# A change to a kernel

A Trainium2 kernel in Tile. Each change is traced through the code before it is run; then its result is given, and at the end why.

## The inputs

From the reference program:

~~~python
D_MODEL = 1024
BATCH = 1
SEQ = 256
DEPTH = 2
HEAD_DIM = 64
ROPE_THETA = 10000.0
EPS = 1e-6
Q_BLOCK = 128
A_HEADS = 4
MOBA_BLOCK = 256
MOBA_TOPK = 3
B_HEADS = 8
B_KV_HEADS = 2
WINDOW = 128
C_HEADS = 4
C_HALF = HEAD_DIM // 2
N_BRANCH = 3
D_FF = 2816
CONV_W = 3
A_W = A_HEADS * HEAD_DIM
B_QW = B_HEADS * HEAD_DIM
B_KVW = B_KV_HEADS * HEAD_DIM
C_W = C_HEADS * HEAD_DIM
IN_SIZES = (A_W, A_W, A_W, B_QW, B_KVW, B_KVW, C_W, C_W, C_W, N_BRANCH * D_MODEL)
IN_COLS = sum(IN_SIZES)
SPLIT_POINTS = tuple(np.cumsum(IN_SIZES)[:-1].tolist())
RWKV_HEADS = 8
RWKV_HEAD_DIM = 64
RWKV_WIDTH = RWKV_HEADS * RWKV_HEAD_DIM
DECAY_LORA = 64
AAA_LORA = 64
GATE_LORA = 128
RWKV_GN_EPS = 64e-5
RWKV_COLS = 3 * RWKV_WIDTH + DECAY_LORA + AAA_LORA + GATE_LORA
CONF_WIDTH = 256
CONF_CONV_WIDTH = 31
CONF_COLS = 2 * CONF_WIDTH
SHORT_WIDTH = 256
SHORT_CONV_WIDTH = 3
SHORT_COLS = 3 * SHORT_WIDTH
N_BRANCHES = 3
GATE_COLS = N_BRANCHES * D_MODEL
N_EXPERTS = 8
TOP_K = 2
def setup_inputs(seed=0):
    out = dict(first_inputs(seed))
    for name, value in second_inputs(seed + 1).items():
        if name != "x":
            out[name + "_2"] = value
    return out
def setup_inputs(seed=0):
    import zlib
    import numpy as np
    out = dict(_drawn_inputs(seed))
    spreads = {}
    factors = {'qn_a': 7.883,
     'kn_a': 8.0,
     'qn_b': 8.0,
     'kn_b': 8.0,
     'sinks': 7.046,
     'qn_c': 3.396,
     'kn_c': 3.256,
     'subln': 3.274,
     'conv_b': 4.725,
     'rwkv_w2_2': 8.0,
     'rwkv_a0_2': 5.546,
     'rwkv_k_k_2': 43.535,
     'rwkv_k_a_2': 7.489,
     'rwkv_ln_g_2': 30.483,
     'rwkv_ln_b_2': 29.517,
     'conf_dw_b_2': 5.206,
     'conf_ln_g_2': 21.696,
     'conf_ln_b_2': 23.408}
    for name, (base, spread) in spreads.items():
        noise = np.random.default_rng([zlib.crc32(name.encode()), seed]).standard_normal(out[name].shape)
        drawn = base * np.exp(spread * noise) if base else spread * noise
        out[name] = __import__('jax').numpy.asarray(drawn.astype(out[name].dtype))
    for name, factor in factors.items():
        out[name] = (out[name] * factor).astype(out[name].dtype)
    return out
~~~

## The kernel

This version passes the check below. Parts that the changes do not touch are left out, as marked.

~~~python
import math
from contextlib import ExitStack
import numpy as np
import concourse.bass as bass
import concourse.tile as tile
from concourse import mybir
from concourse._compat import with_exitstack
F32 = mybir.dt.float32
F32R = mybir.dt.float32r
I32 = mybir.dt.int32
AF = mybir.ActivationFunctionType
ALU = mybir.AluOpType
AX = mybir.AxisListType
PSUM = bass.MemoryType.PSUM
T = 256
D = 1024
FF = 2816
NEG = -1.0e30
RAW_BUFS = 3
TG_BUFS = 4
R2_BUFS = 39
S2_BUFS = 15
B4_BUFS = 7
M2_BUFS = 13
HL_BUFS = 3
ALPHA = (2.0 * 2) ** 0.25
DECAY_C = math.exp(-0.5)
BC1 = {}
_o = 0
for _n, _s in (("qn_a", 64), ("kn_a", 64), ("qn_b", 64), ("kn_b", 64), ("qn_c", 32), ("kn_c", 32),
               ("sinks", 8), ("lam_q1", 32), ("lam_k1", 32), ("lam_q2", 32), ("lam_k2", 32), ("subln", 64)):
    BC1[_n] = (_o, _o + _s)
    _o += _s
# ... lines 34 to 38 left out
for _n, _s in (("mu", 14), ("w0", 4), ("a0", 4), ("k_k", 4), ("k_a", 4), ("r_k", 4), ("ln_g", 4), ("ln_b", 4),
               ("dw", 62), ("dw_b", 2), ("cln_g", 2), ("cln_b", 2), ("sdw", 6)):
    COL2[_n] = (_o, _o + _s)
    _o += _s
COL2_N = _o
CST = {}
# ... lines 45 to 50 left out
CST_N = _o
def constants():
    c = np.zeros((128, CST_N), np.float32)
    def put(n, a):
        lo, hi = CST[n]
        c[:, lo:hi] = a
# ... lines 57 to 71 left out
    for b in (1, 2, 4, 8, 16, 32):
        rb, cb = s // b, t // b
        lev.append((rb % 2 == 1) & (cb == rb - 1))
    put("lev", np.concatenate(lev, 1))
    rb, cb = s, t
# ... lines 77 to 88 left out
    for dim in (64, 32):
# ... lines 90 to 92 left out
        cs, sn = np.cos(ang), np.sin(ang)
        rope.append(np.stack([np.concatenate([cs, cs], 1), np.concatenate([-sn, sn], 1)], 1))
    r = np.concatenate(rope, 2).reshape(2, 128, 2 * 96).transpose(1, 0, 2)
    return c, masks, bs.reshape(4, 256), np.ascontiguousarray(r, dtype=np.float32)
def units(w, kt, cols):
    k, n = w.shape[-2:]
    lead = w.shape[:-2]
    a = w.reshape(lead + (k // (128 * kt), kt, 128, n // cols, cols))
    nl = len(lead)
    a = a.transpose(tuple(range(nl)) + (nl + 3, nl, nl + 2, nl + 1, nl + 4))
    return np.ascontiguousarray(a).reshape(lead + (-1, 128, kt * cols))
def colvec(v):
    return np.ascontiguousarray(v.reshape(-1, 128).T)
QB_PERM = [0, 4, 1, 5, 2, 6, 3, 7]
def prep(inp):
# ... lines 108 to 117 left out
    wpb = a["w_pb"].reshape(2, 8, 64, D)[:, QB_PERM].reshape(2, 512, D)
    wp = units(np.concatenate([a["w_pa"], wpb, a["w_pc"]], 1), 8, 256)
    wo = units(a["w_out"], 2, 1024)
    wu = a["w_up"].reshape(2, D, 2, 22, 128).transpose(0, 1, 3, 2, 4).reshape(2, D, 2 * FF)
    wu = units(wu, 8, 256)
    wd = units(a["w_down"], 2, 1024)
    o["w1"] = np.concatenate(u + [g.reshape(2, 12, 128, 2048), wp, wo, wu, wd], 1)
    bc = [a[n][:, QB_PERM] if n == "sinks" else a[n] for n in BC1]
    o["bc1"] = np.concatenate(bc, 1)
# ... lines 127 to 134 left out
    g = units(wi[:, :, 3072:], 8, 256).reshape(2, 3, 4, 128, 2048).transpose(0, 2, 1, 3, 4)
    wp = units(np.concatenate([a["conf_w_o_2"], a["short_w_o_2"], a["rwkv_w_o_2"]], 1), 8, 256)
    wo = units(a["w_out_2"], 2, 1024)
    o["w2"] = np.concatenate([f, g.reshape(2, 12, 128, 2048), wp, wo], 1)
    gu = np.stack([a["ffn_w_gate_2"][0].reshape(D, 22, 128), a["ffn_w_up_2"][0].reshape(D, 22, 128)], 2)
    o["wf"] = np.concatenate([units(gu.reshape(D, 2 * FF), 8, 256), units(a["ffn_w_down_2"][0], 2, 1024)], 0)
    mg, mu_ = a["moe_w_gate_2"][0], a["moe_w_up_2"][0]
    blk = []
    for w in (mg, mu_):
        m = units(w[:, :, :2560], 4, 512).reshape(8, 5, 2, 128, 2048)
        t = units(w[:, :, 2560:], 8, 256)
        blk.append((m, t))
    main = np.stack([blk[0][0], blk[1][0]], 2).reshape(8, 20, 128, 2048)
    tail = np.concatenate([blk[0][1], blk[1][1]], 1)
# ... lines 149 to 155 left out
    for i in range(2):
        c = [colvec(a["rwkv_mu_2"][i])]
        for n in ("w0", "a0", "k_k", "k_a", "r_k", "ln_g", "ln_b"):
            c.append(colvec(a[f"rwkv_{n}_2"][i].reshape(-1)))
        c.append(a["conf_dw_2"][i].reshape(31, 2, 128).transpose(2, 1, 0).reshape(128, 62))
        for n in ("dw_b", "ln_g", "ln_b"):
            c.append(colvec(a[f"conf_{n}_2"][i]))
        c.append(a["short_dw_2"][i].reshape(3, 2, 128).transpose(2, 1, 0).reshape(128, 6))
        cols.append(np.concatenate(c, 1))
    o["col2"] = np.stack(cols)
    o["bc2"] = np.stack([a["ln1_g_2"], a["ln1_b_2"], a["ln2_g_2"], a["ln2_b_2"]], 1)
# ... lines 167 to 169 left out
class Kern:
    def __init__(self, ctx, tc, aps):
        self.tc, self.nc, self.a = tc, tc.nc, aps
        nc = self.nc
        E = ctx.enter_context
        self.cp = E(tc.tile_pool(name="cp", bufs=1))
        self.dp = E(tc.tile_pool(name="dp", bufs=1, space=bass.MemoryType.DRAM))
        self.nwp = 0
        self.mp = E(tc.tile_pool(name="mp", bufs=1))
        self.ps = E(tc.tile_pool(name="ps", bufs=1, space=PSUM))
        self.cst = self.cp.tile([128, CST_N], F32, name="cst")
        nc.gpsimd.dma_start(self.cst, aps["cst"])
        self.eps = {}
    def weights(self, ctx, raw, hl):
        self.wp = ctx.enter_context(self.tc.tile_pool(name="wp%d" % self.nwp, bufs=1))
        self.nwp += 1
        self.raw_bufs, self.hl_bufs = raw, hl
    def c(self, n):
        lo, hi = CST[n]
        return self.cst[:, lo:hi]
    def acc(self, shape, nm="acc"):
        return self.ps.tile(shape, F32, name="acc", bufs=4)
    def mmt(self, shape):
        return self.ps.tile(shape, F32, name="mm", bufs=2)
    def trt(self, shape):
        return self.ps.tile(shape, F32, name="tr", bufs=2)
    def unit(self, src, halves=(0, 1)):
        nc = self.nc
        raw = self.wp.tile([128, 2048], F32, name="wraw", bufs=self.raw_bufs)
        sl = slice(1024 * halves[0], 1024 * halves[-1] + 1024)
        nc.sync.dma_start(raw[:, sl], src[:, sl])
        hl = {}
        for n in halves:
            s = slice(1024 * n, 1024 * n + 1024)
            h = self.wp.tile([128, 1024], F32R, name="wh", bufs=self.hl_bufs)
            l = self.wp.tile([128, 1024], F32R, name="wl", bufs=self.hl_bufs)
            nc.scalar.activation(h, raw[:, s], AF.Copy)
            nc.vector.tensor_tensor(l, raw[:, s], h.bitcast(F32), op=ALU.subtract)
            hl[n] = (h, l)
        def get(c0, n):
            h, l = hl[c0 // 1024]
            c0 %= 1024
            return h[:, c0:c0 + n], l[:, c0:c0 + n]
        return get
    def mm3(self, out, st, mv, start, stop):
        nc = self.nc
        nc.tensor.matmul(out, st[0], mv[0], start=start, stop=False)
        nc.tensor.matmul(out, st[0], mv[1], start=False, stop=False)
        nc.tensor.matmul(out, st[1], mv[0], start=False, stop=stop)
    def split(self, h, l, src, scale=None):
        nc = self.nc
        if scale is None:
            nc.scalar.activation(h, src, AF.Copy)
            nc.vector.tensor_tensor(l, src, h.bitcast(F32), op=ALU.subtract)
        elif isinstance(scale, float):
            nc.scalar.activation(h, src, AF.Copy, scale=scale)
            nc.vector.scalar_tensor_tensor(l, src, scale, h.bitcast(F32), op0=ALU.mult, op1=ALU.subtract)
        else:
            nc.scalar.activation(h, src, AF.Identity, scale=scale)
            nc.vector.scalar_tensor_tensor(l, src, scale, h.bitcast(F32), op0=ALU.mult, op1=ALU.subtract)
    def rsq(self, ss, n, eps, name):
        nc = self.nc
        shp = list(ss.shape)
        big = shp[-1] > 16
        name, nb = ("big", 1) if big else (name, 2)
        v = self.mp.tile(shp, F32, name=name + "_v", bufs=nb)
        s = self.mp.tile(shp, F32, name=name + "_s", bufs=nb)
        r = self.mp.tile(shp, F32, name=name + "_r", bufs=nb)
        nc.vector.tensor_scalar(v, ss, 1.0 / n, eps, op0=ALU.mult, op1=ALU.add)
        nc.scalar.activation(s, v, AF.Sqrt)
        nc.vector.reciprocal(r, s)
        nc.vector.tensor_tensor(s, r, r, op=ALU.mult)
        nc.vector.tensor_tensor(s, s, v, op=ALU.mult)
        nc.vector.tensor_scalar(s, s, -0.5, 1.5, op0=ALU.mult, op1=ALU.add)
        nc.vector.tensor_tensor(r, r, s, op=ALU.mult)
        return r
    def transpose_x(self, src, gain=None):
        nc = self.nc
        h = self.mp.tile([128, 8, T], F32R, name="xTh", bufs=1)
        l = self.mp.tile([128, 8, T], F32R, name="xTl", bufs=1)
        for k2 in range(4):
            p = self.trt([128, 2, 2, 128])
            for k in range(2):
                for a in range(2):
                    nc.tensor.transpose(p[:, k, a, :], src[a, k2 // 2][:, (2 * (k2 % 2) + k) * 128:(2 * (k2 % 2) + k + 1) * 128],
                                        self.c("ident"))
            if gain is None:
                self.split(h[:, 2 * k2:2 * k2 + 2, :], l[:, 2 * k2:2 * k2 + 2, :], p.rearrange("p k a t -> p k (a t)"))
            else:
                for k in range(2):
                    kk = 2 * k2 + k
                    self.split(h[:, kk, :], l[:, kk, :], p[:, k].rearrange("p a t -> p (a t)"), gain[:, kk:kk + 1])
        return h, l
    def rms_T(self, x, gain):
        nc = self.nc
        s4 = self.mp.tile([128, 4], F32, name="ss4", bufs=2)
# ... lines 266 to 269 left out
        ss = self.mp.tile([128, 2], F32, name="ss", bufs=2)
# ... lines 271 to 278 left out
    def s2(self):
        return self.mp.tile([128, 512], F32, name="s2", bufs=S2_BUFS)
    def s2v(self):
        return self.s2().rearrange("p (a b) -> p a b", a=2)
    def load_x(self):
        self.x = {}
        for a in range(2):
            for h in range(2):
                self.x[a, h] = self.s2()
                self.nc.sync.dma_start(self.x[a, h], self.a["x"][a * 128:a * 128 + 128, h * 512:h * 512 + 512])
    def ws(self, out, u, xT, kts, col, cols=256, k0=0):
        for n, k in enumerate(kts):
            self.mm3(out, u(k * cols + col, 128), (xT[0][:, k0 + n], xT[1][:, k0 + n]),
                     n == 0, n == len(kts) - 1)
    def tgt(self):
        return self.gp.tile([128, 2, T], F32, name="tg", bufs=self.tg_bufs)
    def gate(self, src):
        u = self.unit(src)
        tg = self.tgt()
        p = self.mmt([128, 2, T])
        for m in range(2):
            self.ws(p[:, m], u, self.xT, range(8), m * 128)
        self.nc.scalar.activation(tg, p, AF.Tanh, scale=0.5)
        return tg
    def merge(self, m, u, yT, k0, kn, tg, acc=True):
        nc = self.nc
        p = self.trt([128, 2, T])
        for f in range(2):
            self.ws(p[:, f], u, yT, range(k0, k0 + kn), f * 128)
        nc.vector.scalar_tensor_tensor(tg, tg, 1.0, p, op0=ALU.add, op1=ALU.mult)
        if m is None:
            return tg
        nc.vector.tensor_tensor(m, m, tg, op=ALU.add)
        return m
    def w_out(self, srcs, ms):
        accs = [self.acc([128, 512]) for _ in range(4)]
        for j, s in enumerate(srcs):
            m = ms(j)
            mh, ml = self.hl_pair()
            self.split(mh, ml, m, 0.5)
            self.xs_unit(accs, self.unit(s), (mh, ml), j == 0, j == len(srcs) - 1)
        return accs
    def xs_unit(self, accs, u, xT, first, last):
        for k in range(2):
            for a in range(2):
                for hf in range(2):
                    ts = slice(a * 128, a * 128 + 128)
                    self.mm3(accs[2 * a + hf], (xT[0][:, k, ts], xT[1][:, k, ts]), u(k * 1024 + hf * 512, 512),
                             first and k == 0, last and k == 1)
    def norm_rope(self, ps, a, nh, d, ct, st, dst):
# ... lines 329 to 332 left out
        ss = self.ap_.tile([128, 16], F32, name="hss", bufs=2)
# ... lines 334 to 340 left out
        hh = nh // g
        t2 = sq
        v4 = lambda z, lo, hi: z[:, :n].rearrange("p (g h d) -> p g h d", g=g, d=d)[:, :, :, lo:hi]
        bc = lambda z, lo, hi: z[:, :, None, lo:hi].to_broadcast([128, g, hh, hi - lo])
        nc.vector.tensor_tensor(v4(dst, 0, d), v4(xn, 0, d), bc(ct, 0, d), op=ALU.mult)
        nc.vector.tensor_tensor(v4(t2, 0, d // 2), v4(xn, d // 2, d), bc(st, 0, d // 2), op=ALU.mult)
        nc.vector.tensor_tensor(v4(t2, d // 2, d), v4(xn, 0, d // 2), bc(st, d // 2, d), op=ALU.mult)
        nc.vector.tensor_tensor(dst[:, :n], dst[:, :n], t2[:, :n], op=ALU.add)
    def rope_tabs(self, bc):
        nc = self.nc
        rp = self.ap_.tile([128, 2, 2 * 96], F32, name="rope", bufs=1)
        nc.gpsimd.dma_start(rp, self.a["rope"])
        tabs = {}
        for nm, d, gl in (("a", 64, ("qn_a", "kn_a")), ("b", 64, ("qn_b",)), ("bk", 64, ("kn_b",)),
                          ("c", 32, ("qn_c", "kn_c"))):
            ct = self.ap_.tile([128, 2, len(gl), d], F32, name="ct" + nm, bufs=1)
            st = self.ap_.tile([128, 2, len(gl), d], F32, name="st" + nm, bufs=1)
            tab = rp.rearrange("p a (s e) -> p a s e", s=2)
            o = 0 if d == 64 else 64
            for gi, g in enumerate(gl):
# ... lines 361 to 369 left out
    def heads4(self, heads, masks, scale, sink=None):
        nc = self.nc
        mx = self.ap_.tile([128, 4, 2], F32, name="mx", bufs=2)
        nb = self.ap_.tile([128, 4, 2], F32, name="nb", bufs=2)
        den = self.ap_.tile([128, 4, 2], F32, name="den", bufs=2)
        r = self.ap_.tile([128, 4, 2], F32, name="rden", bufs=2)
        P = self.ap_.tile([128, 4, 384], F32, name="P", bufs=2)
        for h, (q, k) in enumerate(heads):
# ... lines 378 to 380 left out
            for t, sl in enumerate((slice(0, 128), slice(128, 384))):
                nc.vector.tensor_tensor_reduce(P[:, h, sl], s[:, sl], masks[:, sl], 1.0, NEG, op0=ALU.add, op1=ALU.max,
                                               accum_out=mx[:, h, t:t + 1])
        if sink is None:
            nc.vector.tensor_scalar(nb, mx, -scale, None, op0=ALU.mult)
        else:
            sk = sink[:, :, None].to_broadcast([128, 4, 2])
            nc.vector.scalar_tensor_tensor(nb, mx, scale, sk, op0=ALU.mult, op1=ALU.max)
            nc.vector.tensor_scalar(nb, nb, -1.0, None, op0=ALU.mult)
        for h in range(4):
            for t, sl in enumerate((slice(0, 128), slice(128, 384))):
                nc.scalar.activation(P[:, h, sl], P[:, h, sl], AF.Exp, scale=scale, bias=nb[:, h, t:t + 1],
                                     accum_out=den[:, h, t:t + 1])
        if sink is not None:
            es = self.ap_.tile([128, 4, 2], F32, name="es", bufs=2)
# ... lines 396 to 400 left out
    def pT(self, p, eng):
        nc = self.nc
        t = self.trt([128, 3, 128])
        for b in range(3):
            nc.tensor.transpose(t[:, b, :], p[:, b * 128:(b + 1) * 128], self.c("ident"))
        o = self.ap_.tile([128, 3, 128], F32, name="pT", bufs=3)
        if eng:
            nc.scalar.activation(o, t, AF.Copy)
        else:
            nc.vector.tensor_copy(o, t)
        return o
    def attn_layer(self, i):
        nc, a_ = self.nc, self.a
        w = a_["w1"]
        ctx = ExitStack()
        with ctx:
            self.weights(ctx, 3, 4)
            self.ap_ = ctx.enter_context(self.tc.tile_pool(name="ap%d" % i, bufs=1))
            self.gp, self.tg_bufs = self.ap_, 12
            col = self.ap_.tile([128, COL1_N], F32, name="col1", bufs=1)
            nc.gpsimd.dma_start(col, a_["col1"][i])
            bc = self.ap_.tile([128, BC1_N], F32, name="bc1", bufs=1)
            nc.gpsimd.dma_start(bc, a_["bc1"][i:i + 1].to_broadcast([128, BC1_N]))
            B = lambda n: bc[:, BC1[n][0]:BC1[n][1]]
            tabs = self.rope_tabs(bc)
            masks = self.ap_.tile([128, 2, 384], F32, name="masks", bufs=1)
            nc.gpsimd.dma_start(masks, a_["masks"])
            lp = self.ap_.tile([128, 2, 32], F32, name="lp", bufs=1)
            l2 = self.ap_.tile([128, 2], F32, name="l2", bufs=1)
            nlam = self.ap_.tile([128, 1], F32, name="nlam", bufs=1)
# ... lines 431 to 437 left out
            sg = self.ap_.tile([128, 64], F32, name="sg", bufs=1)
# ... lines 439 to 441 left out
            V = self.ap_.tile([128, 2, 640], F32, name="V", bufs=1)
            QA = self.ap_.tile([128, 5, T], F32, name="Q", bufs=2)
            QB = self.ap_.tile([128, 5, T], F32, name="Q", bufs=2)
            QC = self.ap_.tile([128, 5, T], F32, name="Q", bufs=2)
            def to_T(src, nb, dst, b0, a):
                p = self.trt([128, nb, 128])
                for b in range(nb):
                    nc.tensor.transpose(p[:, b], src[:, b * 128:(b + 1) * 128], self.c("ident"))
                nc.scalar.activation(dst[:, b0:b0 + nb, a * 128:(a + 1) * 128], p, AF.Copy)
            for g in range(4):
                us = [self.unit(w[i, 2 * g + kh]) for kh in range(2)]
# ... lines 453 to 478 left out
            yh = self.ap_.tile([128, 8, T], F32R, name="yTh", bufs=1)
            yl = self.ap_.tile([128, 8, T], F32R, name="yTl", bufs=1)
            self.yT = (yh, yl)
            def hd(Q, qb, kb, base, n):
                return Q[base:base + n, qb, :], Q[base:base + n, kb, :]
            def plain(heads, mk, scale, sink, vcols, kt0):
                P, r = self.heads4(heads, masks[:, mk], scale, sink)
                for t, sl in enumerate((slice(0, 128), slice(128, 384))):
                    nc.vector.tensor_tensor(P[:, :, sl], P[:, :, sl],
# ... lines 488 to 505 left out
            for hp in range(2):
                P, r = self.heads4([hd(QC, hp, 2 + hp, 32 * c, 32) for c in range(4)], masks[:, 0],
                                   32 ** -0.5, None)
                rl = self.ap_.tile([128, 4, 2], F32, name="rl", bufs=2)
# ... lines 510 to 525 left out
            ss = self.ap_.tile([128, 8], F32, name="ycs", bufs=1)
# ... lines 527 to 536 left out
            self.split(yh[:, 6:8], yl[:, 6:8], p.rearrange("p b a t -> p b (a t)"))
            tg = [[self.gate(w[i, 9 + 3 * j + b]) for b in range(3)] for j in range(4)]
            def merged(j):
                u = self.unit(w[i, 21 + j])
                m = None
                for b, (k0, kn) in enumerate(((0, 2), (2, 4), (6, 2))):
                    m = self.merge(m, u, tuple(z[:, k0:k0 + kn] for z in self.yT), k0, kn, tg[j][b])
                return m
            self.hl_pair = lambda: [self.ap_.tile([128, 2, T], F32R, name=n, bufs=1) for n in ("mh", "ml")]
            accs = self.w_out([w[i, 25 + j] for j in range(4)], merged)
            for a in range(2):
                for hf in range(2):
                    nc.vector.tensor_tensor(self.x[a, hf], self.x[a, hf], accs[2 * a + hf], op=ALU.add)
    def mlp_layer(self, i):
        nc, a_ = self.nc, self.a
        w = a_["w1"]
        ctx = ExitStack()
        self.weights(ctx, 4, 7)
        fp = ctx.enter_context(self.tc.tile_pool(name="fp%d" % i, bufs=1))
        col = fp.tile([128, COL1_N], F32, name="col1", bufs=1)
        nc.gpsimd.dma_start(col, a_["col1"][i])
        cw = col[:, COL1["conv_w"][0]:COL1["conv_w"][1]]
        cb = col[:, COL1["conv_b"][0]:COL1["conv_b"][1]]
        with ctx:
            xT = self.rms_T(self.x, col[:, COL1["mlp_norm"][0]:COL1["mlp_norm"][1]])
            accs = [self.acc([128, 512]) for _ in range(4)]
            for j in range(22):
# ... lines 564 to 568 left out
                for m in range(2):
                    f = 2 * j + m
                    nc.scalar.activation(y[:, m], p[:, m], AF.Identity, scale=cw[:, 88 + f:89 + f], bias=cb[:, f:f + 1])
                    for s in (1, 2):
                        nc.vector.scalar_tensor_tensor(y[:, m, s:], p[:, m, :T - s],
                                                       cw[:, (2 - s) * 44 + f:(2 - s) * 44 + f + 1], y[:, m, s:],
                                                       op0=ALU.mult, op1=ALU.add)
                if j % 2 == 0:
                    gt = (fp.tile([128, 2, T], F32R, name="gh", bufs=2), fp.tile([128, 2, T], F32R, name="gl", bufs=2))
# ... lines 578 to 584 left out
    def glu(self, fp, g, v, gh, gl):
        nc = self.nc
        n = g.shape[-1]
        th = fp.tile([128, n], F32, name="th", bufs=2)
        nc.scalar.activation(th, g, AF.Tanh, scale=0.5)
        nc.vector.scalar_tensor_tensor(th, th, 1.0, g, op0=ALU.add, op1=ALU.mult)
        nc.vector.scalar_tensor_tensor(th, th, 0.5, v, op0=ALU.mult, op1=ALU.mult)
        self.split(gh, gl, th)
    def fm_pair(self, u, xT):
        p = self.mmt([128, 2, T])
        for m in range(2):
            self.ws(p[:, m], u, xT, range(8), m * 128)
        return p
    def conv_fm(self, dst, src, taps, n, bias=None):
        nc = self.nc
        if bias is None:
            nc.scalar.activation(dst, src, AF.Identity, scale=taps[:, n - 1:n])
        else:
            nc.scalar.activation(dst, src, AF.Identity, scale=taps[:, n - 1:n], bias=bias)
        for s in range(1, n):
            nc.vector.scalar_tensor_tensor(dst[:, s:], src[:, :T - s], taps[:, n - 1 - s:n - s], dst[:, s:],
                                           op0=ALU.mult, op1=ALU.add)
    def hybrid_layer(self, i):
        nc, a_ = self.nc, self.a
        w = a_["w2"]
        ctx = ExitStack()
        with ctx:
            self.weights(ctx, 2, 3)
            rp = self.rp = ctx.enter_context(self.tc.tile_pool(name="rp%d" % i, bufs=1))
            self.gp, self.tg_bufs = rp, 14
            col = rp.tile([128, COL2_N], F32, name="col2", bufs=1)
            nc.gpsimd.dma_start(col, a_["col2"][i])
            C = lambda n: col[:, COL2[n][0]:COL2[n][1]]
            lora = rp.tile([128, 2, 512], F32, name="lora", bufs=1)
            nc.gpsimd.dma_start(lora, a_["lora"][i].rearrange("p (s n) -> p s n", s=2))
            bsel = rp.tile([4, 2, 128], F32, name="bsel", bufs=1)
            nc.gpsimd.dma_start(bsel, a_["bsel"].rearrange("p (f m) -> p f m", f=2))
            hc = rp.tile([128, 14 + 8 + 8 + 62 + 4], F32, name="hc", bufs=1)
            om, hw0, ha0 = hc[:, 0:14], hc[:, 14:18], hc[:, 18:22]
            hka, oka, dwh = hc[:, 22:26], hc[:, 26:30], hc[:, 30:92]
            hlg, hlb = hc[:, 92:94], hc[:, 94:96]
            V = nc.vector
# ... lines 627 to 630 left out
            V.tensor_scalar(oka, C("k_a"), -0.5, 1.0, op0=ALU.mult, op1=ALU.add)
            V.tensor_scalar(dwh, C("dw"), 0.5, None, op0=ALU.mult)
            V.tensor_scalar(hlg, C("cln_g"), 0.5, None, op0=ALU.mult)
            V.tensor_scalar(hlb, C("cln_b"), 0.5, None, op0=ALU.mult)
            rst = rp.tile([128, 512], F32, name="rst", bufs=1)
# ... lines 636 to 638 left out
            spill = self.dp.tile([128, 4, 512], F32, name="spill", bufs=1)
# ... lines 640 to 642 left out
            ytiles = lambda: (rp.tile([128, 4, T], F32R, name="yTh", bufs=1), rp.tile([128, 4, T], F32R, name="yTl", bufs=1))
            yT2 = yh, yl = ytiles()
            def shifted(p, f0, dst):
                for m in range(2):
                    f = f0 + m
                    nc.scalar.activation(dst[:, m], p[:, m], AF.Identity, scale=om[:, f:f + 1])
                    V.scalar_tensor_tensor(dst[:, m, 1:], p[:, m, :T - 1], C("mu")[:, f:f + 1], dst[:, m, 1:],
                                           op0=ALU.mult, op1=ALU.add)
            pq = self.s2v()
            shifted(self.fm_pair(self.unit(w[i, 0]), xT), 12, pq)
            nc.scalar.activation(pq[0:64, 0], pq[0:64, 0], AF.Tanh)
            nc.scalar.activation(pq[:, 1], pq[:, 1], AF.Tanh, scale=0.5)
            V.tensor_scalar(pq[:, 1], pq[:, 1], 1.0, 0.5, op0=ALU.add, op1=ALU.mult)
            finals = []
            for g in range(2):
                tl = []
                for n, f0 in ((1, 4), (2, 0), (3, 8)):
                    t = rp.tile([128, 2, T], F32, name="krv"[n - 1] + "t", bufs=1)
                    shifted(self.fm_pair(self.unit(w[i, 3 * g + n]), xT), f0 + 2 * g, t)
                    tl.append(t)
                finals.append(self.rwkv_group(g, ytiles, tl[1], tl[0], tl[2], pq, lora, bsel, rst, C, hw0, ha0, hka, oka))
            th = self.tgt()
            p = self.fm_pair(self.unit(w[i, 7]), xT)
            nc.scalar.activation(th, p, AF.Tanh, scale=0.5)
            p = self.fm_pair(self.unit(w[i, 8]), xT)
            u = self.tgt()
            V.scalar_tensor_tensor(u, th, 1.0, p, op0=ALU.add, op1=ALU.mult)
            cv = self.tgt()
            for m in range(2):
                self.conv_fm(cv[:, m], u[:, m], dwh[:, 31 * m:31 * m + 31], 31, C("dw_b")[:, m:m + 1])
            gc = self.tgt()
            nc.scalar.activation(gc, self.fm_pair(self.unit(w[i, 9]), xT), AF.Copy)
            p = self.fm_pair(self.unit(w[i, 10]), xT)
            q = self.tgt()
            V.tensor_tensor(q, gc, p, op=ALU.mult)
            sy = self.tgt()
            for m in range(2):
                self.conv_fm(sy[:, m], q[:, m], C("sdw")[:, 3 * m:3 * m + 3], 3)
            p = self.fm_pair(self.unit(w[i, 11]), xT)
            V.tensor_tensor(sy, sy, p, op=ALU.mult)
            self.split(yh[:, 2:4], yl[:, 2:4], sy)
            mu = self.trt([128, T])
            for m in range(2):
                nc.tensor.matmul(mu, self.c("ones"), cv[:, m], start=m == 0, stop=m == 1)
            d = self.tgt()
            for m in range(2):
                V.scalar_tensor_tensor(d[:, m], mu, -1.0 / 256, cv[:, m], op0=ALU.mult, op1=ALU.add)
            sq = self.tgt()
            nc.scalar.activation(sq, d, AF.Square)
            vr = self.trt([128, T])
            for m in range(2):
                nc.tensor.matmul(vr, self.c("ones"), sq[:, m], start=m == 0, stop=m == 1)
            r = self.rsq(vr, 256, 1e-5, "cf")
            V.tensor_tensor(d, d, r[:, None, :].to_broadcast([128, 2, T]), op=ALU.mult)
            th = self.tgt()
            z = self.tgt()
            for m in range(2):
                nc.scalar.activation(th[:, m], d[:, m], AF.Tanh, scale=hlg[:, m:m + 1], bias=hlb[:, m:m + 1])
                nc.scalar.activation(z[:, m], d[:, m], AF.Identity, scale=C("cln_g")[:, m:m + 1],
                                     bias=C("cln_b")[:, m:m + 1])
            V.scalar_tensor_tensor(z, th, 1.0, z, op0=ALU.add, op1=ALU.mult)
            self.split(yh[:, 0:2], yl[:, 0:2], z, 0.5)
            ms, tg0 = [], []
            for j in range(4):
                tg0.append(self.gate(w[i, 12 + 3 * j]))
                t1, t2 = [self.gate(w[i, 13 + 3 * j + b]) for b in range(2)]
                u = self.unit(w[i, 24 + j], (0,))
                m = self.merge(None, u, tuple(z[:, 0:2] for z in yT2), 0, 2, t1)
                ms.append(self.merge(m, u, tuple(z[:, 2:4] for z in yT2), 2, 2, t2))
            for fin in finals:
                fin()
            def merged(j):
                u = self.unit(w[i, 24 + j], (1,))
                return self.merge(ms[j], u, self.yT, 4, 4, tg0[j])
            self.hl_pair = lambda: [rp.tile([128, 2, T], F32R, name="m2", bufs=M2_BUFS) for n in range(2)]
            accs = self.w_out([w[i, 28 + j] for j in range(4)], merged)
            for n, k in enumerate(self.x):
                self.x[k] = self.s2()
                nc.gpsimd.dma_start(self.x[k], spill[:, n])
        self.post_ln(i, 0, accs)
    def rwkv_group(self, g, ytiles, r, k, v, pq, lora, bsel, rst, C, hw0, ha0, hka, oka):
        nc, V, rp = self.nc, self.nc.vector, self.rp
        HF = (slice(0, 64), slice(64, 128))
        fc = lambda z: z.rearrange("p f (c t) -> p (f c) t", t=64)
        big = lambda n: rp.tile([128, 8, 128], F32, name="b4", bufs=B4_BUFS)
        med = lambda n: rp.tile([128, 8, 64], F32, name="m2", bufs=M2_BUFS)
        def lo(sl, x):
            p = self.acc([128, 2, T])
            for m in range(2):
                f = 2 * g + m
                nc.tensor.matmul(p[:, m], lora[sl, x, f * 128:(f + 1) * 128], pq[sl, x], start=True, stop=True)
            return p
        F = range(2 * g, 2 * g + 2)
        p = lo(slice(0, 64), 0)
        tz = self.s2v()
        for m, f in enumerate(F):
            nc.scalar.activation(tz[:, m], p[:, m], AF.Tanh, scale=0.5, bias=hw0[:, f:f + 1])
        p = lo(slice(64, 128), 0)
        ta = self.s2v()
        for m, f in enumerate(F):
            nc.scalar.activation(ta[:, m], p[:, m], AF.Tanh, scale=0.5, bias=ha0[:, f:f + 1])
        V.tensor_scalar(tz, tz, 1.0, -0.5 * DECAY_C, op0=ALU.add, op1=ALU.mult)
        L = self.s2v()
# ... lines 746 to 748 left out
        nc.scalar.activation(Pi, L, AF.Exp)
        nc.scalar.activation(Pv, L, AF.Exp, scale=-1.0)
        PC = rp.tile([128, 8, 1], F32, name="PC", bufs=2)
        V.tensor_copy(PC, fc(Pi)[:, :, 63:64])
# ... lines 753 to 758 left out
        rn = rp.tile([4, T], F32, name="rn", bufs=1)
        t8 = rp.tile([4, T], F32, name="t8", bufs=1)
# ... lines 761 to 771 left out
        for m, f in enumerate(F):
            nc.scalar.activation(kp[:, m], ta[:, m], AF.Identity, scale=hka[:, f:f + 1], bias=oka[:, f:f + 1])
        V.tensor_tensor(kp, kp, k, op=ALU.mult)
        V.scalar_tensor_tensor(ta, ta, 1.0, kk, op0=ALU.add, op1=ALU.mult)
        BE, KR = big("BE"), big("KR")
# ... lines 777 to 789 left out
        MN = []
        for h, sl in enumerate(HF):
            mn = big("MN%d" % h)
            for q in range(2):
                p = self.acc([128, 4, 128])
                for c in range(4):
                    nc.tensor.matmul(p[:, c], BE[sl, 4 * q + c], KR[sl, 4 * q + c], start=True, stop=True)
                V.tensor_tensor(mn[:, 4 * q:4 * q + 4], p, mk[:, None, :].to_broadcast([128, 4, 128]), op=ALU.mult)
            MN.append(mn)
        ident = self.c("ident")
        BT = big("BT")
# ... lines 801 to 811 left out
        SV = [med("SV%d" % h) for h in range(2)]
# ... lines 813 to 819 left out
        eye = self.c("eye2")
        b8 = lambda z: z[:, None, :].to_broadcast([128, 8, 64])
        Ti, TT = med("Ti"), med("TT")
        def tiles(out, lhs, rhs):
            for c in range(8):
                for h, sl in enumerate(HF):
                    nc.tensor.matmul(out[sl, c], lhs(h, sl, c), rhs(h, sl, c), start=True, stop=True)
# ... lines 827 to 829 left out
        p = self.acc([128, 8, 64])
        tiles(p, lambda h, sl, c: MN[h][sl, c, 0:64], lambda h, sl, c: eye[sl])
        V.tensor_tensor(Ti, p, b8(lev[:, 0]), op=ALU.mult)
        V.tensor_tensor(Ti, Ti, b8(eye), op=ALU.add)
        for l in range(1, 6):
            p = self.acc([128, 8, 64])
            tiles(p, lambda h, sl, c: MN[h][sl, c, 0:64], lambda h, sl, c: Ti[sl, c])
            X = med("X")
            V.tensor_tensor(X, p, b8(lev[:, l]), op=ALU.mult)
            p2 = self.acc([128, 8, 64])
            if l < 5:
                p = self.acc([128, 8, 64])
                tiles(p, lambda h, sl, c: TT[sl, c], lambda h, sl, c: X[sl, c])
            tiles(p2, lambda h, sl, c: X[sl, c], lambda h, sl, c: TT[sl, c])
            if l < 5:
                V.tensor_tensor(Ti, Ti, p, op=ALU.add)
            V.tensor_tensor(TT, TT, p2, op=ALU.add)
        KT = med("KT")
        p = self.acc([128, 8, 64])
        tiles(p, lambda h, sl, c: Kt[sl, c], lambda h, sl, c: TT[sl, c])
        nc.scalar.activation(KT, p, AF.Copy)
        W = med("W")
# ... lines 852 to 858 left out
        S = None
        cf = lambda z, c: z.rearrange("p (f c) t -> p f c t", f=2)[:, :, c]
        for c in range(4):
            p = self.acc([128, 2, 64])
# ... lines 863 to 870 left out
            if c < 3:
# ... lines 872 to 875 left out
                Sn = rp.tile([128, 2, 64], F32, name="S", bufs=3)
# ... lines 877 to 890 left out
            if c < 3:
                S = Sn
# ... lines 893 to 900 left out
        for m, f in enumerate(F):
            nc.scalar.activation(ob[:, m], ob[:, m], AF.Identity, scale=C("ln_g")[:, f:f + 1], bias=C("ln_b")[:, f:f + 1])
        V.tensor_tensor(ob, ob, bv, op=ALU.add)
        V.tensor_tensor(ob, ob, lo(slice(0, 128), 1), op=ALU.mult)
        def final():
            if g == 0:
                self.yT = ytiles()
            self.split(self.yT[0][:, 2 * g:2 * g + 2], self.yT[1][:, 2 * g:2 * g + 2], ob)
        return final
    def head_sum(self, sq):
        s = self.trt([4, T])
        sel = self.c("sel4").rearrange("p (f h) -> p f h", f=2)
        for m in range(2):
            self.nc.tensor.matmul(s, sel[:, m], sq[:, m], start=m == 0, stop=m == 1)
        return s
    def head_bcast(self, bsel, r):
        p = self.acc([128, 2, T])
        for m in range(2):
            self.nc.tensor.matmul(p[:, m], bsel[:, m], r, start=True, stop=True)
        return p
    def post_ln(self, i, n, accs):
# ... lines 922 to 930 left out
        mv = mp.tile([128, 2, 2], F32, name="mv", bufs=2)
        for a in range(2):
            st = mp.tile([128, 2, 6], F32, name="bnst", bufs=2)
            for hf in range(2):
                if accs is not None:
                    V.scalar_tensor_tensor(x[a, hf], x[a, hf], ALPHA, accs[2 * a + hf], op0=ALU.mult, op1=ALU.add)
                V.bn_stats(st[:, hf], x[a, hf])
# ... lines 938 to 940 left out
            for hf in range(2):
                xv = x[a, hf]
                V.scalar_tensor_tensor(xv, xv, mv[:, a, 0:1], gb[0, hf], op0=ALU.subtract, op1=ALU.mult)
                V.scalar_tensor_tensor(xv, xv, r[:, a:a + 1], gb[1, hf], op0=ALU.mult, op1=ALU.add)
    def ffn_layer(self, i):
        nc = self.nc
        w = self.a["wf"]
        ctx = ExitStack()
        with ctx:
            self.weights(ctx, 4, 7)
            fp = ctx.enter_context(self.tc.tile_pool(name="ff", bufs=1))
            xT = self.transpose_x(self.x)
            accs = [self.acc([128, 512]) for _ in range(4)]
            for j in range(22):
                p = self.fm_pair(self.unit(w[j]), xT)
                if j % 2 == 0:
                    gt = (fp.tile([128, 2, T], F32R, name="gh", bufs=2), fp.tile([128, 2, T], F32R, name="gl", bufs=2))
                self.glu(fp, p[:, 0], p[:, 1], gt[0][:, j % 2], gt[1][:, j % 2])
                if j % 2 == 1:
                    self.xs_unit(accs, self.unit(w[22 + j // 2]), gt, j == 1, j == 21)
        self.post_ln(i, 1, accs)
    def moe_layer(self, i):
        nc, V, a_ = self.nc, self.nc.vector, self.a
        w = a_["wm"]
        x = self.x
        xp = x
        xT = self.transpose_x(xp)
        ctx = ExitStack()
        with ctx:
            self.weights(ctx, 4, 4)
            ep = self.ep = ctx.enter_context(self.tc.tile_pool(name="ep", bufs=1))
            t_ = lambda shape, n, dt=F32, b=1: ep.tile(shape, dt, name=n, bufs=b)
            rr = t_([128, 8, 8], "rr")
            nc.gpsimd.dma_start(rr, a_["router"].rearrange("p (k e) -> p k e", k=8))
            rh, rl = t_([128, 8, 8], "rh", F32R), t_([128, 8, 8], "rl", F32R)
            self.split(rh, rl, rr)
            lg = t_([128, 2, 8], "lg")
            p = self.trt([128, 2, 8])
            for a in range(2):
# ... lines 980 to 1023 left out
            xh = self.mp.tile([128, 2, D], F32R, name="xTh", bufs=1)
            xl = self.mp.tile([128, 2, D], F32R, name="xTl", bufs=1)
            for a in range(2):
                for h in range(2):
                    sl = slice(h * 512, h * 512 + 512)
                    self.split(xh[:, a, sl], xl[:, a, sl], xp[a, h])
                    nc.scalar.activation(xp[a, h], xp[a, h], AF.Copy, scale=ALPHA)
            regs = [nc.values_load(cnt[0:1, e:e + 1], min_val=0, max_val=T) for e in range(8)]
            for e in range(8):
# ... lines 1033 to 1037 left out
    def r2(self, *shape):
        t = self.ep.tile([128, 512], F32R, name="r2", bufs=R2_BUFS)
        if len(shape) == 2:
            return t.rearrange("p (a b) -> p a b", a=shape[0])
        return t
    def expert(self, e, w, xs, pos, We, xp, nb):
# ... lines 1044 to 1046 left out
        for b in range(nb):
            d = ep.tile([128, 2, 128], F32R, name="Dm", bufs=3)
            for a in range(2):
                V.tensor_scalar(d[:, a], self.c("iota"), pos[b][:, a, e:e + 1], None, op0=ALU.is_equal)
            Dm.append(d)
            p = self.trt([128, 2, 128])
            for a in range(2):
                nc.tensor.transpose(p[:, a], d[:, a].bitcast(F32), self.c("ident"))
            t = ep.tile([128, 2, 128], F32R, name="Et", bufs=3)
            nc.scalar.activation(t, p, AF.Copy)
            Et.append(t)
        xg = [[], []]
        kp = 4 // nb
# ... lines 1060 to 1071 left out
        GT = []
# ... lines 1073 to 1099 left out
        py = [[self.mmt([128, 512]) if b == 0 else self.acc([128, 512]) for hf in range(2)] for b in range(nb)]
# ... lines 1101 to 1122 left out
    def block2(self, layers, nof=False):
        for i in layers:
            self.hybrid_layer(i)
            if nof:
                return
            if i == 0:
                self.ffn_layer(i)
            else:
                self.moe_layer(i)
    def store_x(self, out):
        for (a, h), t in self.x.items():
            self.nc.sync.dma_start(out[a * 128:a * 128 + 128, h * 512:h * 512 + 512], t)
    def block1(self, layers):
        for i in layers:
            self.attn_layer(i)
            self.mlp_layer(i)
@with_exitstack
def tile_kernel(ctx, tc, aps, out, b1=(0, 1), b2=(0, 1), nof=False):
    k = Kern(ctx, tc, aps)
    k.load_x()
    k.block1(b1)
    k.block2(b2, nof)
    k.store_x(out)
def kernel(**inputs):
    import concourse.bacc as _bacc
    from concourse.bass_utils import run_bass_kernel_spmd as _run
    arrays = prep(inputs)
    nc = _bacc.Bacc("TRN2", target_bir_lowering=False, num_devices=1)
    aps = {n: nc.dram_tensor(f"in_{n}_dram", v.shape, mybir.dt.from_np(v.dtype), kind="ExternalInput").ap()
           for n, v in arrays.items()}
    out = nc.dram_tensor("out_0_dram", (T, D), F32, kind="ExternalOutput").ap()
    with tile.TileContext(nc) as tc:
        tile_kernel(tc, aps, out)
    r = _run(nc, [{f"in_{n}_dram": v for n, v in arrays.items()}], core_ids=[0])
    return r.results[0]["out_0_dram"].reshape(1, T, D)
~~~

## The check

Each version is built for the chip and then run in the instruction-level simulator with its race detector on. The run must end, and the outputs must be finite and agree with the reference within bounds. A version can fail by a data race, a semaphore race, a deadlock, NaN or inf, wrong values, a read of memory that it has not written, or a refusal by the build. The simulator fills memory that was never written with NaN and refuses most reads of bytes that still belong to an earlier tile. Tile gives a tile its slot at its first write; tiles of one tag take their slots in the order in which the code first writes them, while other ready work may be reordered; a deadlock over slots is found when the kernel is built.

## Change 1, to the kernel above

~~~diff
--- before.py
+++ after.py
@@ -21,6 +21,7 @@
 R2_BUFS = 39
 S2_BUFS = 15
 B4_BUFS = 7
+NG1 = 1
 M2_BUFS = 13
 HL_BUFS = 3
 ALPHA = (2.0 * 2) ** 0.25
@@ -667,9 +668,6 @@
             p = self.fm_pair(self.unit(w[i, 8]), xT)
             u = self.tgt()
             V.scalar_tensor_tensor(u, th, 1.0, p, op0=ALU.add, op1=ALU.mult)
-            cv = self.tgt()
-            for m in range(2):
-                self.conv_fm(cv[:, m], u[:, m], dwh[:, 31 * m:31 * m + 31], 31, C("dw_b")[:, m:m + 1])
             gc = self.tgt()
             nc.scalar.activation(gc, self.fm_pair(self.unit(w[i, 9]), xT), AF.Copy)
             p = self.fm_pair(self.unit(w[i, 10]), xT)
@@ -681,6 +679,11 @@
             p = self.fm_pair(self.unit(w[i, 11]), xT)
             V.tensor_tensor(sy, sy, p, op=ALU.mult)
             self.split(yh[:, 2:4], yl[:, 2:4], sy)
+            tg = [[self.gate(w[i, 12 + 3 * j + b]) for b in range(3)] for j in range(NG1)]
+            cv = self.tgt()
+            for m in range(2):
+                self.conv_fm(cv[:, m], u[:, m], dwh[:, 31 * m:31 * m + 31], 31, C("dw_b")[:, m:m + 1])
+            tg += [[self.gate(w[i, 12 + 3 * j + b]) for b in range(3)] for j in range(NG1, 4)]
             mu = self.trt([128, T])
             for m in range(2):
                 nc.tensor.matmul(mu, self.c("ones"), cv[:, m], start=m == 0, stop=m == 1)
@@ -702,18 +705,16 @@
                                      bias=C("cln_b")[:, m:m + 1])
             V.scalar_tensor_tensor(z, th, 1.0, z, op0=ALU.add, op1=ALU.mult)
             self.split(yh[:, 0:2], yl[:, 0:2], z, 0.5)
-            ms, tg0 = [], []
+            ms = []
             for j in range(4):
-                tg0.append(self.gate(w[i, 12 + 3 * j]))
-                t1, t2 = [self.gate(w[i, 13 + 3 * j + b]) for b in range(2)]
                 u = self.unit(w[i, 24 + j], (0,))
-                m = self.merge(None, u, tuple(z[:, 0:2] for z in yT2), 0, 2, t1)
-                ms.append(self.merge(m, u, tuple(z[:, 2:4] for z in yT2), 2, 2, t2))
+                m = self.merge(None, u, tuple(z[:, 0:2] for z in yT2), 0, 2, tg[j][1])
+                ms.append(self.merge(m, u, tuple(z[:, 2:4] for z in yT2), 2, 2, tg[j][2]))
             for fin in finals:
                 fin()
             def merged(j):
                 u = self.unit(w[i, 24 + j], (1,))
-                return self.merge(ms[j], u, self.yT, 4, 4, tg0[j])
+                return self.merge(ms[j], u, self.yT, 4, 4, tg[j][0])
             self.hl_pair = lambda: [rp.tile([128, 2, T], F32R, name="m2", bufs=M2_BUFS) for n in range(2)]
             accs = self.w_out([w[i, 28 + j] for j in range(4)], merged)
             for n, k in enumerate(self.x):
~~~

### Trace

**Step 1. The hunks in order.**
- Hunk 1 adds the module constant `NG1 = 1`. It is not a buffer count.
- Hunk 2 removes the `cv = self.tgt()` and `conv_fm` lines from between `u` and `gc`.
- Hunk 3 adds, after the split into `yh[:, 2:4]`, three gates (j = 0), then `cv` with its two 31-tap convolutions, then nine gates (j = 1..3). It touches tag `tg` in pool `rp`, PSUM tag `mm`, and tags `wraw`, `wh`, `wl`.
- Hunk 4 removes the gate calls from the merge loop, which now reads `tg[j][1]` and `tg[j][2]`. `merged` reads `tg[j][0]`.

**Step 2. Names and indices.** `NG1` is read in `range(NG1)` and `range(NG1, 4)`, giving j = 0, then 1, 2, 3. The unit index is `12 + 3 * j + b`: 12, 13, 14 for j = 0, 18, 19, 20 for j = 2, and 21, 22, 23 for j = 3. The old indices were `12 + 3 * j` and `13 + 3 * j + b`, the same set. The old `t1` is b = 0 in `13 + 3*j + b`, so it equals `tg[j][1]`. `t2` equals `tg[j][2]`, and `tg0[j]` equals `tg[j][0]`. `dwh`, `C("dw_b")` and `u` exist before the moved convolution. The arithmetic is unchanged, so no wrong value comes from the mapping.

**Step 3. Does `u` survive until the moved `conv_fm`?** `u` is a `tg` tile read by `conv_fm(cv[:, m], u[:, m], ...)`. Tile releases a tile only after all its accessors, and between `u` and `cv` only `gc`, `q`, `sy` and three gates are first written. With `th` and `u` that is eight tiles before `cv`, below 14. `u` keeps its slot. Closed.

**Step 4. PSUM and weights for the gates.** Each `gate` takes `p = self.mmt([128, 2, T])`, 2 KiB per partition, one bank, with two slots. Its only reader is the Tanh activation into `tg`. The weight tiles are consumed by the split and the matmuls. For the first trip (unit 12), a middle trip (unit 18) and the last (unit 23), each release depends only on the split, the matmuls and that Tanh, so these tags advance as long as the Tanh can obtain a `tg` slot. The operands are the same kinds as before: a ScalarE read of PSUM and write to SBUF, and VectorE convolution from SBUF. No engine rule is newly met. The question moves to tag `tg`.

**Step 5. Slots of tag `tg` in this layer.** `self.gp, self.tg_bufs = rp, 14` fixes 14 slots, and the diff does not raise that. In first-write order:
1. `th`
2. `u`
3. `gc`
4. `q`
5. `sy`
6. to 8. gates `tg[0][0..2]`
9. `cv`
10. to 18. gates `tg[1..3][0..2]`
19. `d`
20. `sq`
21. second `th`
22. `z`

Numbers 1 to 14 fill empty slots. Number 15 can use the first `th`, which ended with the write of `u`. Number 16 can use `u`, finished after `conv_fm`. Number 17 can use `gc`, read by `q`. Number 18 can use `q`, read by the `sy` convolution. Each of these ends without depending on a later `tg` tile. Closed through 18.

**Step 6. `d`.** Tile 19 can use the slot of `sy`, whose last reader is `self.split(yh[:, 2:4], yl[:, 2:4], sy)`. That is earlier and independent. Live at this point: 12 gates, `cv` and `d`, which is 14. All slots are full.

**Step 7. `sq`.** Is a slot free? `cv` is last read by `V.scalar_tensor_tensor(d[:, m], mu, -1.0 / 256, cv[:, m], ...)`, so after `d` is complete its slot returns to the free pool. `sq` can take it if slots come from any released tile. Live: 12 gates, `d`, `sq` = 14. If slots instead had to rotate strictly, tile 20 would wait on tile 6, `tg[0][0]`, which fails already. The looser reading is followed further.

**Step 8. Second `th`.** `sq` is last read by the `vr` matmuls, so its slot is released. `th[:, 0]` is then written from `d[:, 0]`. Live: 12 gates, `d`, `th` = 14.

**Step 9. `z`.** The next write is `nc.scalar.activation(z[:, m], d[:, m], AF.Identity, ...)` for m = 0. It needs a fifteenth tile. Can `d` be gone? No: this instruction reads `d[:, 0]`, and m = 1 reads `d[:, 1]`. Can `th` be gone? No: `V.scalar_tensor_tensor(z, th, 1.0, z, ...)` reads it after `z` is written, and `th[:, 1]` is still to be written. One of the 12 gates would have to end first.

**Step 10. Can any gate end before `z`?**
- `tg[j][1]`: its merge uses `yT2[:, 0:2]`, produced by `self.split(yh[:, 0:2], yl[:, 0:2], z, 0.5)`. It depends on `z`, and is also kept as `ms[j]`.
- `tg[j][2]`: its last reader is `nc.vector.tensor_tensor(m, m, tg, op=ALU.add)` with m = `tg[j][1]`, which must first be merged from `z`.
- `tg[j][0]`: its last access is the same addition inside `merged(j)`, onto `ms[j]`, again after `z`. It also needs the second `ytiles()`, whose single slots are freed only after the merges that read `yT2`.

All four j behave alike: 4 × 3 = 12 gates wait on `z`, and `z` waits on one of 14 slots held by those 12, `d` and `th`. That is a closed cycle.

**Step 11. Can reordering break the cycle?** Tiles of one tag are first written in code order, so gates 10 to 18 cannot be postponed past `z`. Reordering other ready work cannot end a gate, since each gate's end depends on `z` through data. The left-out lines of `hybrid_layer` stand before `ytiles` and cannot remove these reads. The printed setting of 14 precedes them, and no printed line changes it.

**Step 12. Contrast with the old order.** Before, `z` was written with no gate tile allocated, and its split ended before the gates were needed. During the merge loop at most four `ms`, four `tg0` and a passing `t2` were held, nine in all, which fits 14. The hoisting of all 12 gates above `d`, `sq`, `th` and `z` creates the excess.

**Step 13. Remaining places.** `finals` still runs after the merges that read `yT2`. The `m2` and `s2` tags are untouched. SBUF size does not grow, because slot counts are unchanged. No new unordered access appears, as Tile tracks the moved reads.

**Step 14. Weighing.** The only fault found is the slot cycle on tag `tg`: 15 simultaneous tiles against 14 slots, certain on every schedule and met while the kernel is built, in the first hybrid layer. Nothing numerical is reached before it. The forecast is a deadlock over slots, reported by the build.

Verdict before the run: it deadlocks (chance of passing: 3 in 100).

### Result

The version deadlocked.

~~~text
DeadlockException: Deadlock detected!
Tile yTh_11603 (needed by I-11605, InstActivation from kernel.py::223) is waiting for a slot of tag 'yTh' (without tag= or offset=, a tile's tag is its name) of pool 'rp0' (bufs=1); all of that tag's slots are held by yTh_8691.
Tile wraw_11650 (needed by I-11651, InstDMACopy from kernel.py::201) is waiting for a slot of tag 'wraw' (without tag= or offset=, a tile's tag is its name) of pool 'wp4' (bufs=2); all of that tag's slots are held by wraw_11568, wraw_11613.
Tile wh_11570 (needed by I-11572, InstActivation from kernel.py::207) is waiting for a slot of tag 'wh' (without tag= or offset=, a tile's tag is its name) of pool 'wp4' (bufs=3); all of that tag's slots are held by wh_11465, wh_11500, wh_11535.
Tile tg_11455 (needed by I-11457, InstActivation from kernel.py::704) is waiting for a slot of tag 'tg' (without tag= or offset=, a tile's tag is its name) of pool 'rp0' (bufs=14); all of that tag's slots are held by tg_10647, tg_10708, tg_10769, tg_10893, tg_10954, tg_11015, tg_11076, tg_11137, tg_11198, tg_11259, tg_11320, tg_11381, tg_11435, tg_11454.
If the tiles on a line above must be live at the same time, raise bufs= for their tag or give some of them another tag.
  line 1155, in kernel: with tile.TileContext(nc) as tc:
~~~

## Trying a fix

Step 9 found it. In the message tg_11455 is z, and the 14 held slots are the 12 gates, d (tg_11435) and the second th (tg_11454). A repair can spare one tile before the merges; z can overwrite d, which has no later reader, without more SBUF.

~~~diff
--- before.py
+++ after.py
@@ -699,5 +699,5 @@
             V.tensor_tensor(d, d, r[:, None, :].to_broadcast([128, 2, T]), op=ALU.mult)
             th = self.tgt()
-            z = self.tgt()
+            z = d
             for m in range(2):
                 nc.scalar.activation(th[:, m], d[:, m], AF.Tanh, scale=hlg[:, m:m + 1], bias=hlb[:, m:m + 1])
~~~

The live peak becomes 12 gates, d and one of cv, sq or th, which is 14. Each half of d is read into th before the Identity activation overwrites it element by element, so values stay. No space is added. The merges can then free yTh, wraw and wh, whose waits follow from the tg cycle. The risk left is a second slot cycle in the merge part or a numerical margin; neither is apparent. Chance of passing: 91 in 100.

The patched version passed the check.

The pass confirms that sparing one `tg` tile removes the cycle, and that no further slot deadlock lay behind it. It does not tell how near the bounds the outputs are, and the patched version was not run on a chip. The patch cures the fault and keeps all 12 gates hoisted. It gives up only a separate tile for `z`: each half is written after the Tanh on the same engine has read it.

## Why change 1 failed

Two rules decide the case: tiles of one tag are first written in code order, and a slot is freed only after the last access to its tile. The first comes from the check's text; for the second the message bears it out, since it lists the slots as still held. Before the change, the merge loop's gates came after `z` in that order, so `z` could always be written and the gates never stood in its way.

On a chip. The build stops while the instructions are being ordered, so no program exists and nothing reaches a chip.

The trace in hindsight. Steps 5 to 10 decided it: the ordered list of `tg` tiles, then the cycle that closes at `z`. These steps hold.

Step 7 left open whether slots rotate strictly. The result settles it: under strict rotation `sq` would have stuck on `tg[0][0]`, but the wait is at the later `z`, so `sq` found a slot. Step 10's remark on the second `ytiles()` is borne out by the `yTh` line. The pass of the patched version shows that the waits on the other three tags had no cause of their own.

To carry over. When a change hoists allocations of a tag above other tiles of that tag, list the tiles in first-write order and count those live at each later first write against `bufs`. For every holder, ask whether its last access depends, through data or through another slot wait, on the tile about to be written or on a tile that comes later in that order.
